# A change to a kernel

A Trainium2 kernel in raw Bass. Each change is traced through the code before it is run; then its result is given, and at the end why.

## The inputs

From the reference program:

~~~python
D_MODEL = 1024
BATCH = 1
SEQ = 512
DEPTH = 2
N_MIXERS = 2
N_POOL_LAYERS = (DEPTH + 1) // 2
N_SGU_LAYERS = DEPTH // 2
POOL_WINDOWS = (2, 4, 8, 16)
POOL_GROUPS = 4
POOL_WIDTH = D_MODEL
POOL_GROUP_DIM = POOL_WIDTH // POOL_GROUPS
SGU_CHUNK = 128
SGU_HEADS = 4
SGU_WIDTH = 2 * D_MODEL
SGU_HEAD_DIM = SGU_WIDTH // SGU_HEADS
N_EXPERTS = 64
TOP_K = 8
N_GROUPS = 8
TOPK_GROUPS = 4
EXPERT_DIM = D_MODEL // 4
SHARED_DIM = EXPERT_DIM
ROUTED_SCALE = 2.5
EXPERT_BLOCK = 128
DEEPNORM_ALPHA = (2 * DEPTH) ** 0.25
DEEPNORM_BETA = (8 * DEPTH) ** -0.25
LN_EPS = 1e-5
kernel_name = "hybrid_pool_sgu_moe_deepnorm"
_drawn_inputs = setup_inputs
def setup_inputs(seed: int = 0) -> dict:
    key = jax.random.key(seed)
    keys = iter(jax.random.split(key, 32))
    def nrm(shape, scale):
        return jax.random.normal(next(keys), shape, jnp.float32) * scale
    beta = DEEPNORM_BETA
    return {
        "x": nrm((BATCH, SEQ, D_MODEL), 1.0),
        "pool_w_in": nrm((N_POOL_LAYERS, D_MODEL, POOL_WIDTH), D_MODEL ** -0.5),
        "pool_w_grp": nrm((N_POOL_LAYERS, POOL_GROUPS, POOL_GROUP_DIM, POOL_GROUP_DIM), POOL_GROUP_DIM ** -0.5),
        "pool_scale": 1.0 + nrm((N_POOL_LAYERS, POOL_WIDTH), 0.1),
        "pool_w_out": nrm((N_POOL_LAYERS, POOL_WIDTH, D_MODEL), beta * POOL_WIDTH ** -0.5),
        "sgu_w_in": nrm((N_SGU_LAYERS, D_MODEL, 2 * SGU_WIDTH), D_MODEL ** -0.5),
        "sgu_b_in": nrm((N_SGU_LAYERS, 2 * SGU_WIDTH), 0.02),
        "sgu_ln_g": 1.0 + nrm((N_SGU_LAYERS, SGU_WIDTH), 0.1),
        "sgu_ln_b": nrm((N_SGU_LAYERS, SGU_WIDTH), 0.02),
        "sgu_w_s": nrm((N_SGU_LAYERS, SGU_HEADS, SGU_CHUNK, SGU_CHUNK), SGU_CHUNK ** -0.5),
        "sgu_b_s": 1.0 + nrm((N_SGU_LAYERS, SGU_HEADS, SGU_CHUNK), 0.1),
        "sgu_w_out": nrm((N_SGU_LAYERS, SGU_WIDTH, D_MODEL), beta * SGU_WIDTH ** -0.5),
        "ln_mix_g": 1.0 + nrm((DEPTH, D_MODEL), 0.1),
        "ln_mix_b": nrm((DEPTH, D_MODEL), 0.02),
        "moe_w_router": nrm((DEPTH, D_MODEL, N_EXPERTS), D_MODEL ** -0.5),
        "moe_router_bias": nrm((DEPTH, N_EXPERTS), 0.01),
        "moe_w_gate": nrm((DEPTH, N_EXPERTS, D_MODEL, EXPERT_DIM), D_MODEL ** -0.5),
        "moe_w_up": nrm((DEPTH, N_EXPERTS, D_MODEL, EXPERT_DIM), D_MODEL ** -0.5),
        "moe_w_down": nrm((DEPTH, N_EXPERTS, EXPERT_DIM, D_MODEL), beta * EXPERT_DIM ** -0.5),
        "moe_sh_gate": nrm((DEPTH, D_MODEL, SHARED_DIM), D_MODEL ** -0.5),
        "moe_sh_up": nrm((DEPTH, D_MODEL, SHARED_DIM), D_MODEL ** -0.5),
        "moe_sh_down": nrm((DEPTH, SHARED_DIM, D_MODEL), beta * SHARED_DIM ** -0.5),
        "ln_ffn_g": 1.0 + nrm((DEPTH, D_MODEL), 0.1),
        "ln_ffn_b": nrm((DEPTH, D_MODEL), 0.02),
    }
def setup_inputs(seed=0):
    import zlib
    import numpy as np
    out = dict(_drawn_inputs(seed))
    spreads = {}
    factors = {'sgu_b_in': 3.479, 'sgu_ln_b': 4.292}
    for name, (base, spread) in spreads.items():
        noise = np.random.default_rng([zlib.crc32(name.encode()), seed]).standard_normal(out[name].shape)
        drawn = base * np.exp(spread * noise) if base else spread * noise
        out[name] = __import__('jax').numpy.asarray(drawn.astype(out[name].dtype))
    for name, factor in factors.items():
        out[name] = (out[name] * factor).astype(out[name].dtype)
    return out
~~~

## The kernel

This version passes the check below. Parts that the changes do not touch are left out, as marked.

~~~python
from contextlib import ExitStack
import concourse.bass as bass
from concourse import mybir
ALU = mybir.AluOpType
ACT = mybir.ActivationFunctionType
AX = mybir.AxisListType
F32 = mybir.dt.float32
F32R = mybir.dt.float32r
U32 = mybir.dt.uint32
I32 = mybir.dt.int32
P = 128
BANK = 512
CAP = 112
RING = 12
SIZES = (64, 80, CAP)
AHEAD = 5
ROWS = 4
WAYS = 4
LATE = 4096
COLS = 4
LN_EPS = 1e-5
ROUTED_SCALE = 2.5
WINDOWS = (2, 4, 8, 16)
def count(i, r, div=1, mul=1):
    return i * (mul // div) + mul * (r // div)
def wait(eng, sem, value):
    if isinstance(value, int) and value <= 0:
        return
    eng.wait_ge(sem, value)
def hybrid_trunk(nc, x, pool_w_in, pool_w_grp, pool_scale, pool_w_out, sgu_w_in, sgu_b_in, sgu_ln_g, sgu_ln_b,
                 sgu_w_s, sgu_b_s, sgu_w_out, ln_mix_g, ln_mix_b, moe_w_router, moe_router_bias, moe_w_gate,
                 moe_w_up, moe_w_down, moe_sh_gate, moe_sh_up, moe_sh_down, ln_ffn_g, ln_ffn_b, out):
    _, S, D = x.shape
    DEPTH, E, _, F = moe_w_gate.shape
    T = S // P
    K = D // P
    J = F // P
    TOP = 8
    NG = 8
    EG = E // NG
    TOPG = 4
    SW = sgu_w_in.shape[2] // 2
    KS = SW // P
    HEADS = sgu_w_s.shape[1]
    ALPHA = (2 * DEPTH) ** 0.25
    HALF = D // 2
    SH = S // 2
    PASSES = -(-S // CAP)
    assert D == 1024 and S == 512 and F == 256 and E == 64 and SW == 2048 and RING == 3 * WAYS
    UNIT = 2 * D
    LAG = 4
    LAST_BODY = (E - AHEAD) // WAYS
    RAW = (3, 4, 5, 0, 1, 2)
    RAW_UNITS = (4 + 1 + 4, 8 + 8 + 8)
    GROUP_UNIT = 4
    OUT_UNITS = (4, 8)
    SPLITS = (8, 24)
    raw_at, moe_base, loaded = {}, [], [0] * RING
    for l in range(DEPTH):
        for m in range(RAW_UNITS[l]):
            loaded[RAW[m % len(RAW)]] += 1
            raw_at[l, m] = RAW[m % len(RAW)], 16 * loaded[RAW[m % len(RAW)]]
        moe_base.append(list(loaded))
        for u in range(3 * (E + 1)):
            loaded[u % RING] += 1
    split_units = [(l, m) for l in range(DEPTH) for m in range(RAW_UNITS[l]) if (l, m) != (0, GROUP_UNIT)]
    split_no = {unit: n for n, unit in enumerate(split_units)}
    x1_dram = [nc.dram_tensor(f"mixed_rows_{l}", [S, D], F32, kind="Internal").ap() for l in range(DEPTH)]
    picked_dram = [nc.dram_tensor(f"picked_rows_{l}", [S * TOP, D], F32, kind="Internal").ap() for l in range(DEPTH)]
    with ExitStack() as ctx:
        def sb(name, shape, dt=F32):
            return ctx.enter_context(nc.sbuf_tensor(name, shape, dt))
        def sem(name):
            return ctx.enter_context(nc.semaphore(name))
        ps = [ctx.enter_context(nc.psum_tensor(f"ps{i}", [P, BANK], F32)) for i in range(8)]
        def alias(name, at, shape):
            return nc.alloc_sbuf_tensor_at(name, shape, F32R, offset=at)
        def next_place():
            return -(-nc.sbuf_base // 32) * 32
        ring_at = next_place()
        ring = sb("ring", [P, RING, UNIT])
        x_tok = sb("x_tok", [P, T, D])
        xT_at = next_place()
        xT = sb("xT", [P, K, S])
        ident = sb("ident", [P, P])
        before = sb("before", [P, P])
        ones = sb("ones", [P, P])
        lower = sb("lower", [P, NG, NG])
        tok_id = sb("tok_id", [P, T])
        tok_row = sb("tok_row", [P, T])
        wr = sb("wr", [P, DEPTH, K, E])
        rb = sb("rb", [P, DEPTH, E])
        scale_col = sb("scale_col", [P, K])
        sgu_cols = sb("sgu_cols", [P, 3, KS])
        token_idx = [sb(f"token_idx{i}", [P, 1], U32) for i in range(WAYS)]
        row_idx = [sb(f"row_idx{i}", [P, 1], U32) for i in range(WAYS)]
        eps = sb("eps", [P, 1])
        stats = sb("stats", [P, T, 4, 6])
        mv = sb("mv", [P, T, 2])
        std = sb("std", [P, T])
        rstd = sb("rstd", [P, T])
        counts_i = sb("counts_i", [P, E], I32)
        most_i = sb("most_i", [P, 1], I32)
        WORK = 18432
        work_at = next_place()
        work = sb("work", [P, WORK])
        def area(at, *dims):
            n = 1
            for d in dims:
                n *= d
            assert at + n <= WORK
            v = work[:, at:at + n]
            if len(dims) == 2:
                v = v.rearrange("p (a b) -> p a b", a=dims[0])
            if len(dims) == 3:
                v = v.rearrange("p (a b c) -> p a b c", a=dims[0], b=dims[1])
            return v, at + n
        gain_shift, end = area(0, 2, D)
        ZP = 16 + S
        z_pad, at = area(end, 2, ZP)
        win_a, at = area(at, ZP)
        win_b, at = area(at, ZP)
        pooled, at = area(at, K, S)
        yT_at, at = at, at + 2 * K * S
        edge, at = area(at, len(WINDOWS), 16)
        v_tok, at = area(0, T, SW)
        gT, at = area(at, KS, S)
        v_bias, at = area(at, 2, 256)
        wsT, at = area(at, HEADS, P)
        ws_sum, at = area(at, HEADS, P)
        bs_row, at = area(at, HEADS, P)
        gain_late, _ = area(at - 2 * D, 2, D)
        ws_raw, _ = area(T * SW, HEADS, P)
        xg, at = area(end, WAYS, D)
        xgT, at = area(at, 2, K, CAP)
        sil, at = area(at, 2, J * CAP)
        hT_at = at
        hT, at = area(at, 2, J, CAP)
        hT_low_at, at = at, at + 2 * J * CAP
        y_at = at
        y_sb, at = area(at, WAYS, D)
        onehot_at, at = at, at + 2 * T * CAP
        slot_no, at = area(at, CAP)
        table_at, at = at, at + T * E * COLS
        posm, at = area(at, T, E)
        sh_sil, at = area(at, J, S)
        sh_hT, at = area(at, J, S)
        slots, at = area(at, E * 3)
        assert 2 * WAYS >= 2 * ROWS
        rows = [v[:, 2 * n:2 * n + 2, :].rearrange("p k d -> p (k d)") for v in (xg, y_sb) for n in range(WAYS // 2)]
        end_rows = y_at + WAYS * D
        scores, r_at = area(y_at, T, E)
        biased, r_at = area(r_at, T, E)
        top2, r_at = area(r_at, T * NG, 8)
        gscore, r_at = area(r_at, T, NG)
        g_gt, r_at = area(r_at, T, NG, NG)
        g_eq, r_at = area(r_at, T, NG, NG)
        g_rank, r_at = area(r_at, T, NG)
        g_sel, r_at = area(r_at, T, NG)
        g_pen, r_at = area(r_at, T, NG)
        masked, r_at = area(r_at, T, E)
        top8, r_at = area(r_at, T, 8)
        taken, r_at = area(r_at, T, E)
        chosen, r_at = area(r_at, T, E)
        cum_a, r_at = area(r_at, T, E)
        cum_b, r_at = area(r_at, T, E)
        gsum, r_at = area(r_at, T)
        grec, r_at = area(r_at, T)
        most, r_at = area(r_at, 1)
        assert r_at <= end_rows
        xT_high = alias("xT_high", xT_at, [P, K, S])
        xT_low = alias("xT_low", ring_at + 4 * UNIT * 6, [P, K, S])
        w_high = [alias(f"w_high{i}", ring_at + 4 * UNIT * (8 + 2 * i), [P, UNIT]) for i in range(2)]
        w_low = [alias(f"w_low{i}", ring_at + 4 * UNIT * (9 + 2 * i), [P, UNIT]) for i in range(2)]
        yT_high = alias("yT_high", work_at + 4 * yT_at, [P, K, S])
        yT_low = alias("yT_low", work_at + 4 * (yT_at + K * S), [P, K, S])
        gT_high = alias("gT_high", work_at + 4 * T * SW, [P, KS, S])
        gT_low = alias("gT_low", work_at, [P, T, SW])
        onehot = alias("onehot", work_at + 4 * onehot_at, [P, 2, T, CAP])
        table = alias("table", work_at + 4 * table_at, [P, T, E * COLS])
        hT_high = alias("hT_high", work_at + 4 * hT_at, [P, 2, J, CAP])
        hT_low = alias("hT_low", work_at + 4 * hT_low_at, [P, 2, J, CAP])
        down_high = alias("down_high", xT_at, [P, 2, UNIT])
        down_low = alias("down_low", ring_at, [P, RING, UNIT])
        landed = [sem(f"landed{i}") for i in range(RING)]
        consts = sem("consts")
        const_step = sem("const_step")
        small = sem("small")
        rows_used = sem("rows_used")
        rows_summed = sem("rows_summed")
        gain_in = sem("gain_in")
        dve_step = sem("dve_step")
        act_step = sem("act_step")
        out_stored = sem("out_stored")
        carrier = sem("carrier")
        high_ok, low_ok = sem("high_ok"), sem("low_ok")
        out_used = sem("out_used")
        z_ps, z_sb, pooled_ok, grp_ps, grp_hi, grp_sb = map(sem, ("z_ps", "z_sb", "pooled_ok", "grp_ps", "grp_hi", "grp_sb"))
        bias_in = [sem("bias_in0"), sem("bias_in1")]
        v_ps, v_add, v_sb, v_var, v_std, v_ok = map(sem, ("v_ps", "v_add", "v_sb", "v_var", "v_std", "v_ok"))
        ws_in, ws_cut, ws_ps, ws_ok, wsum_ps, wsum_ok = map(sem, ("ws_in", "ws_cut", "ws_ps", "ws_ok", "wsum_ps", "wsum_ok"))
        u_ps, u_sb, sp_ps, gated_ok = map(sem, ("u_ps", "u_sb", "sp_ps", "gated_ok"))
        names = ("mix_ps mix_res "
                 "x1_stored table_ok shg_ps sh_sil_ok sh_h_ok shy_ps base_ok "
                 "o_w o_onehot o_idx_ps o_idx o_gath o_gathered o_t o_xgt_a o_xgt_b o_h o_silu o_hok o_y o_ya o_yb o_scat o_scattered o_done").split()
        L = [{n: sem(f"{n}_{l}") for n in names} for l in range(DEPTH)]
        onehot_ok, idx_ps, idx_ok, t_ps, xgt_a, xgt_b, h_ps, silu_ok, h_ok, y_ps, ya, yb = map(
            sem, ("onehot_ok", "idx_ps", "idx_ok", "t_ps", "xgt_a", "xgt_b", "h_ps", "silu_ok", "h_ok", "y_ps", "ya", "yb"))
        h_step, down_high_ok, down_low_ok = map(sem, ("h_step", "down_high_ok", "down_low_ok"))
        gathered = [sem(f"gathered{i}") for i in range(WAYS)]
        scattered = [sem(f"scattered{i}") for i in range(WAYS)]
        rows_in = [sem(f"rows_in{i}") for i in range(ROWS)]
        logit_ps, score_ok, chosen_ok, pos_ps, slots_ok, zeroed = map(
            sem, ("logit_ps", "score_ok", "chosen_ok", "pos_ps", "slots_ok", "zeroed"))
        norm_var, norm_std, norm_done = map(sem, ("norm_var", "norm_std", "norm_done"))
        x_turned, xT_a, xT_b = map(sem, ("x_turned", "xT_a", "xT_b"))
        def expert_unit(l, i, r, k):
            u = 3 * (r + 1) + k
            place = u % RING
            return place, i * 4 + 16 * (moe_base[l][place] + u // RING + 1)
        def turn_bank(q, t):
            return (2 * (t % 2), 0, 6, 0)[q]
        def v_no(u, t):
            return 2 * t + u if u < 2 else u * T + t
        def gain_of(q):
            return gain_late if q == 2 else gain_shift
        def wait_split_used(eng, n):
            l, m = split_units[n]
            q = m - (RAW_UNITS[l] - OUT_UNITS[l])
            if q >= OUT_UNITS[l] - 2:
                eng.wait_ge(L[l]["mix_ps"], 2 * T)
            elif q >= 0:
                eng.wait_ge(out_used, l * (OUT_UNITS[0] - 2) + q + 1)
            elif l == 0:
                eng.wait_ge(z_ps, 2 * m + 2)
            elif m < 8:
                eng.wait_ge(v_ps, v_no(m, T - 1) + 1)
            else:
                eng.wait_ge(u_ps, 2 * (m - 8) + 2)
        def nth(l, i, r):
            return count(i, r) + l * E
        def uses(l, i, r):
            return count(i, r, WAYS, 16) + 16 + l * 16 * (E // WAYS)
        def wait_scattered(eng, l):
            for b in range(WAYS):
                eng.wait_ge(scattered[b], 16 * (E // WAYS) * (l + 1))
        def gate_up_view(place):
            return ring[:, place, :].rearrange("p (c f) -> p c f", c=K)
        def down_view(place):
            return ring[:, place, :].rearrange("p (j d) -> p j d", j=J)
        block = ctx.enter_context(nc.Block())
        @block.sync
        def _(sp):
            def mixer_sources(l):
                if l == 0:
                    for u in range(4):
                        yield "w", pool_w_in[0][:, u * 256:(u + 1) * 256].rearrange("(p c) f -> p c f", c=K)
                    yield "w", pool_w_grp[0].rearrange("g (k p) d -> p (g k) d", p=P)
                    for u in range(4):
                        yield "r", pool_w_out[0][u * 256:(u + 1) * 256, :].rearrange("(k p) d -> p k d", p=P)
                else:
                    for u in list(range(8, 16)) + list(range(8)):
                        yield "w", sgu_w_in[0][:, u * 256:(u + 1) * 256].rearrange("(p c) f -> p c f", c=K)
                    for u in range(8):
                        yield "r", sgu_w_out[0][u * 256:(u + 1) * 256, :].rearrange("(k p) d -> p k d", p=P)
            def wait_raw_used(l, m):
                if (l, m) == (0, GROUP_UNIT):
                    sp.wait_ge(grp_ps, K)
                else:
                    sp.wait_ge(low_ok, split_no[l, m] + 1)
            def last_raw(l, place):
                return max(m for m in range(RAW_UNITS[l]) if raw_at[l, m][0] == place)
            def load(l, i, r, k, w):
                place, _ = expert_unit(l, 0, r, k)
                src = w[l, bass.ds(count(i, r), 1)].rearrange("o (p c) f -> p (o c f)", p=P)
                sp.dma_start(ring[:, place, :], src).then_inc(landed[place], 16)
            def load_gate_up(l, i, r):
                wait(sp, h_ps, nth(l, i, r) - WAYS + 1)
                load(l, i, r, 0, moe_w_gate)
                load(l, i, r, 1, moe_w_up)
            def load_down(l, i, r):
                wait(sp, y_ps, nth(l, i, r) - WAYS + 1)
                load(l, i, r, 2, moe_w_down)
            def load_rows(l):
                wait_scattered(sp, l)
                sp.wait_ge(L[l]["o_done"], 1)
                picks = picked_dram[l].rearrange("(t p k) d -> t p (k d)", t=T, k=TOP)
                for n in range(T * TOP // 2):
                    if n >= ROWS:
                        used = 2 * (l * T + n // ROWS - 1) + n % ROWS % 2 + 1
                        sp.wait_ge(rows_summed if n % ROWS < 2 else rows_used, used)
                    half = n % (TOP // 2)
                    sp.dma_start(rows[n % ROWS], picks[n // (TOP // 2), :, half * 2 * D:(half + 1) * 2 * D]
                                 ).then_inc(rows_in[n % ROWS], 16)
            EARLY = 3
            for l in range(DEPTH):
                s = L[l]
                for m, (kind, src) in enumerate(mixer_sources(l)):
                    if l > 0 and m == EARLY:
                        load_rows(l - 1)
                    place = raw_at[l, m][0]
                    if m >= len(RAW):
                        wait_raw_used(l, m - len(RAW))
                    elif l > 0:
                        sp.wait_ge(y_ps if place % 3 == 2 else h_ps, l * E - (WAYS - 1 if place >= 3 else 0))
                    dst = ring[:, place, :].rearrange("p (c f) -> p c f", c=K if kind == "w" else 2)
                    sp.dma_start(dst, src).then_inc(landed[place], 16)
                    if l == 0 and m == 0:
                        for t in range(T):
                            sp.dma_start(x_tok[:, t, :], x[0, t * P:(t + 1) * P, :]).then_inc(rows_in[t], 16)
                for k, w in enumerate((moe_sh_gate, moe_sh_up, moe_sh_down)):
                    wait_raw_used(l, last_raw(l, k))
                    sp.dma_start(ring[:, k, :].rearrange("p (c f) -> p c f", c=w.shape[1] // P),
                                 w[l].rearrange("(p c) f -> p c f", p=P)).then_inc(landed[k], 16)
                for r in range(WAYS):
                    for k, w in enumerate((moe_w_gate, moe_w_up, moe_w_down)):
                        place = expert_unit(l, 0, r, k)[0]
                        if r == 0:
                            wait_raw_used(l, last_raw(l, place))
                        elif place < 3:
                            sp.wait_ge(s["shy_ps"] if k == 2 else s["shg_ps"], 2 * T if k == 2 else k + 3)
                        elif place < 8:
                            sp.wait_ge(z_ps if l == 0 else u_ps, K if l == 0 else KS)
                        else:
                            sp.wait_ge(s["mix_ps"], 2 * T)
                        load(l, 0, r, k, w)
                load_gate_up(l, 0, WAYS)
                with sp.Fori(1, E // WAYS - 1) as body:
                    i = body * WAYS
                    for r in range(WAYS):
                        load_down(l, i, r)
                        load_gate_up(l, i, r + 1)
                for r in range(E - WAYS, E):
                    load_down(l, 0, r)
                    if r + 1 < E:
                        load_gate_up(l, 0, r + 1)
                sp.wait_ge(s["table_ok"], 2)
                n_most = sp.value_load(most_i[0:1, 0:1], min_val=0, max_val=S)
                with sp.If(n_most > CAP):
                    sp.wait_ge(y_ps, E * (l + 1))
# ... lines 341 to 360 left out
        def _(pool):
# ... lines 362 to 386 left out
            def load_gain_shift(q, g, b):
                pool.dma_start(gain_of(q)[:, 0, :], g.partition_broadcast(P)).then_inc(gain_in, 16)
                pool.dma_start(gain_of(q)[:, 1, :], b.partition_broadcast(P)).then_inc(gain_in, 16)
            def by_size(l, i, r, move, sizes=SIZES, n_e=None):
                if n_e is None:
                    n_e = pool.value_load(counts_i[0:1, bass.ds(count(i, r), 1)], min_val=0, max_val=S)
                if len(sizes) == 1:
                    move(sizes[0])
                    return
                with pool.If(n_e > sizes[0]):
                    by_size(l, i, r, move, sizes[1:], n_e)
                with pool.Else():
                    move(sizes[0])
            def gather(l, i, r):
                g, b = nth(l, i, r), r % WAYS
                pool.wait_ge(idx_ok, g + 1)
                wait(pool, t_ps, g - WAYS + 1)
                pool.sem_inc(carrier, 1)
                def move(n):
                    pool.indirect_dma_start(
                        out=xg[0:n, b, :], out_offset=None, in_=x1_dram[l][:, :],
                        in_offset=bass.IndirectOffsetOnAxis(ap=token_idx[b][0:n, :], axis=0),
                        bounds_check=last_token, oob_is_err=False).then_inc(gathered[b], 16)
                by_size(l, i, r, move)
            def scatter(l, i, r):
                g, b = nth(l, i, r), r % WAYS
                pool.wait_ge(ya, g + 1)
                pool.wait_ge(yb, g + 1)
                pool.sem_inc(carrier, 1)
                def move(n):
                    pool.indirect_dma_start(
                        out=picked_dram[l][:, :],
                        out_offset=bass.IndirectOffsetOnAxis(ap=row_idx[b][0:n, :], axis=0),
                        in_=y_sb[0:n, b, :], in_offset=None,
                        bounds_check=last_row, oob_is_err=False).then_inc(scattered[b], 16)
                by_size(l, i, r, move)
# ... lines 423 to 502 left out
        def _(act):
            sc = nc.scalar
            chain = [0]
            def link(ins):
                chain[0] += 1
                ins.then_inc(act_step, 1)
                act.wait_ge(act_step, chain[0])
            SMALL_ALL = 16 * (5 + DEPTH)
            def turn(q, tiles=range(T)):
                for t in tiles:
                    act.wait_ge(x_turned, q * T + t + 1)
                    for half in range(2 if q % 2 == 0 else 1):
                        dst = xT_high if q % 2 == 0 else xT
                        m = sc.activation(dst[:, 4 * half:4 * half + 4, t * P:(t + 1) * P],
                                          ps[turn_bank(q, t) + half][:, :].rearrange("p (c n) -> p c n", c=4), ACT.Copy)
                    m.then_inc(xT_a, 1)
            def split_high(n):
                place, there = raw_at[split_units[n]]
                act.wait_ge(landed[place], there)
                if n >= 2:
                    wait_split_used(act, n - 2)
                sc.activation(w_high[n % 2][:, :], ring[:, place, :], ACT.Copy).then_inc(high_ok, 1)
            def norm(q, tiles=range(T)):
                for t in tiles:
                    act.wait_ge(norm_var, q * T + t + 1)
                    if q == 0 and t == 0:
                        act.wait_ge(consts, 11)
                    sc.activation(std[:, t:t + 1], mv[:, t, 1:2], ACT.Sqrt, bias=eps[:, 0:1]).then_inc(norm_std, 1)
            def split_down_high(l, i, r):
                g = nth(l, i, r)
                place, there = expert_unit(l, i, r, 2)
                act.wait_ge(landed[place], there)
                wait(act, y_ps, g - 1)
                sc.activation(down_high[:, r % 2, :], ring[:, place, :], ACT.Copy).then_inc(down_high_ok, 1)
            def silu(l, i, r):
                g = nth(l, i, r)
                act.wait_ge(h_ps, g + 1)
                wait(act, h_ok, g - 1)
                sc.activation(sil[:, r % 2, :], ps[r % 2][:, 0:J * CAP], ACT.Silu).then_inc(silu_ok, 1)
            def xgt_half(l, i, r):
                g = nth(l, i, r)
                act.wait_ge(t_ps, g + 1)
                wait(act, h_ps, g - 1)
                sc.activation(xgT[:, r % 2, 0:4, :], ps[4][:, 0:4 * CAP].rearrange("p (c n) -> p c n", c=4),
                              ACT.Copy).then_inc(xgt_a, 1)
            def y_half(l, i, r):
                g, b = nth(l, i, r), r % WAYS
                act.wait_ge(y_ps, g + 1)
                act.wait_ge(idx_ok, g + 1)
                wait(act, scattered[b], uses(l, i, r) - 16)
                act.sem_inc(carrier, 1)
                sc.activation(y_sb[0:CAP, b, 0:HALF], ps[2][0:CAP, :], ACT.Copy,
                              scale=slots[0:CAP, bass.ds(count(i, r) * 3 + 2, 1)]).then_inc(ya, 1)
# ... lines 556 to 571 left out
                    def y_high(jd):
                        act.wait_ge(grp_ps, jd + 1)
                        sc.activation(yT_high[:, jd, :], ps[4 + jd % 2][:, :], ACT.Copy,
                                      scale=scale_col[:, jd:jd + 1]).then_inc(grp_hi, 1)
# ... lines 576 to 598 left out
                    def gelu(u, t):
                        act.wait_ge(v_add, v_no(u, t) + 1)
                        blk = v_tok[:, t, u * 256:(u + 1) * 256]
                        sc.activation(blk, blk, ACT.Gelu_apprx_tanh).then_inc(v_sb, 1)
# ... lines 603 to 688 left out
        def _(dve):
            ve = nc.vector
            chain = [0]
            def link(ins):
                chain[0] += 1
                ins.then_inc(dve_step, 1)
                dve.wait_ge(dve_step, chain[0])
            def turn(q, tiles=range(T)):
                for t in tiles:
                    banks = [ps[turn_bank(q, t) + half][:, :].rearrange("p (c n) -> p c n", c=4) for half in range(2)]
                    dve.wait_ge(x_turned, q * T + t + 1)
                    if q % 2:
                        ve.tensor_copy(xT[:, 4:8, t * P:(t + 1) * P], banks[1]).then_inc(xT_b, 1)
                        continue
                    dve.wait_ge(xT_a, q * T + t + 1)
                    for half in range(2):
                        at = (slice(None), slice(4 * half, 4 * half + 4), slice(t * P, (t + 1) * P))
                        m = ve.tensor_tensor(xT_low[at], banks[half], xT_high[at].bitcast(F32), ALU.subtract)
                    m.then_inc(xT_b, 1)
            def split_low(n):
                place, there = raw_at[split_units[n]]
                dve.wait_ge(landed[place], there)
                dve.wait_ge(high_ok, n + 1)
                ve.tensor_tensor(w_low[n % 2][:, :], ring[:, place, :], w_high[n % 2][:, :].bitcast(F32),
                                 ALU.subtract).then_inc(low_ok, 1)
            def norm_stats(q, t):
                for h in range(2):
                    link(ve.bn_stats(stats[:, t, h, :], x_tok[:, t, h * HALF:(h + 1) * HALF]))
                ve.bn_aggr(mv[:, t, :], stats[:, t, 0:2, :].rearrange("p a b -> p (a b)")).then_inc(norm_var, 1)
            def norm_apply(q, t):
                dve.wait_ge(norm_std, q * T + t + 1)
                link(ve.reciprocal(rstd[:, t:t + 1], std[:, t:t + 1]))
                xt = x_tok[:, t, :]
                if t == 0:
                    dve.wait_ge(gain_in, 32 * (q + 1))
                link(ve.scalar_tensor_tensor(out=xt, in0=xt, scalar=mv[:, t, 0:1], in1=gain_of(q)[:, 0, :],
                                             op0=ALU.subtract, op1=ALU.mult))
                ve.scalar_tensor_tensor(out=xt, in0=xt, scalar=rstd[:, t:t + 1], in1=gain_of(q)[:, 1, :],
                                        op0=ALU.mult, op1=ALU.add).then_inc(norm_done, 1)
            def onehot_of(l, i, r):
                g = nth(l, i, r)
                wait(dve, idx_ps, g - 1)
                ve.tensor_tensor(onehot[:, r % 2, :, :], slot_no.unsqueeze(1).to_broadcast([P, T, CAP]),
                                 posm[:, :, bass.ds(count(i, r), 1)].to_broadcast([P, T, CAP]), ALU.is_equal
                                 ).then_inc(onehot_ok, 1)
            def indices(l, i, r):
                g = nth(l, i, r)
                dve.wait_ge(idx_ps, g + 1)
                wait(dve, t_ps, g - WAYS + 1)
                ve.tensor_scalar(token_idx[r % WAYS][0:CAP, :], ps[6][0:CAP, 0:1], float(LATE), None, ALU.add)
                ve.tensor_copy(slots[0:CAP, bass.ds(count(i, r) * 3, 2)], ps[6][0:CAP, 0:2])
                ve.tensor_reduce(slots[0:CAP, bass.ds(count(i, r) * 3 + 2, 1)], ps[6][0:CAP, 2:4], axis=AX.X,
                                 op=ALU.add).then_inc(idx_ok, 1)
            def product(l, i, r):
                g = nth(l, i, r)
                dve.wait_ge(silu_ok, g + 1)
                wait(dve, y_ps, g - 1)
                h = sil[:, r % 2, :]
                high, low = [v[:, r % 2, :, :].rearrange("p j n -> p (j n)") for v in (hT_high, hT_low)]
                ve.tensor_tensor(h, h, ps[r % 2][:, J * CAP:2 * J * CAP], ALU.mult).then_inc(h_step, 1)
                dve.wait_ge(h_step, 2 * g + 1)
                ve.tensor_copy(high, h).then_inc(h_step, 1)
                dve.wait_ge(h_step, 2 * g + 2)
                ve.tensor_tensor(low, h, high.bitcast(F32), ALU.subtract).then_inc(h_ok, 1)
            def split_down_low(l, i, r):
                place, _ = expert_unit(l, 0, r, 2)
                dve.wait_ge(down_high_ok, nth(l, i, r) + 1)
                ve.tensor_tensor(down_low[:, place, :], ring[:, place, :], down_high[:, r % 2, :].bitcast(F32),
                                 ALU.subtract).then_inc(down_low_ok, 1)
            def xgt_half(l, i, r):
                g = nth(l, i, r)
                dve.wait_ge(t_ps, g + 1)
                wait(dve, h_ps, g - 1)
                ve.tensor_copy(xgT[:, r % 2, 4:8, :],
                               ps[5][:, 0:4 * CAP].rearrange("p (c n) -> p c n", c=4)).then_inc(xgt_b, 1)
            def y_half(l, i, r):
                g, e, b = nth(l, i, r), count(i, r), r % WAYS
                dve.wait_ge(idx_ok, g + 1)
                wait(dve, scattered[b], uses(l, i, r) - 16)
                ve.tensor_scalar(row_idx[b][0:CAP, :], slots[0:CAP, bass.ds(e * 3 + 1, 1)], float(LATE), None, ALU.add)
                dve.wait_ge(y_ps, g + 1)
                ve.tensor_scalar(y_sb[0:CAP, b, HALF:D], ps[3][0:CAP, :], slots[0:CAP, bass.ds(e * 3 + 2, 1)], None,
                                 ALU.mult).then_inc(yb, 1)
            def route(l):
# ... lines 773 to 775 left out
                for t in range(T):
                    for g in range(NG):
                        m = ve.max(top2[:, t * NG + g, :], biased[:, t, g * EG:(g + 1) * EG])
                link(m)
                link(ve.tensor_tensor(gscore.rearrange("p t g -> p (t g)"), top2[:, :, 0], top2[:, :, 1], ALU.add))
# ... lines 781 to 793 left out
                for t in range(T):
                    m = ve.max(top8[:, t, :], masked[:, t, :])
                link(m)
                for t in range(T):
# ... lines 798 to 821 left out
            def place_tokens(l):
                s = L[l]
                dve.wait_ge(pos_ps, l + 1)
                flat = posm.rearrange("p t e -> p (t e)")
                link(ve.scalar_tensor_tensor(out=flat, in0=ps[3][:, 0:T * E], scalar=1.0,
                                             in1=chosen.rearrange("p t e -> p (t e)"), op0=ALU.add, op1=ALU.mult))
                link(ve.tensor_scalar(flat, flat, -1.0, None, ALU.add))
                link(ve.reduce_max(most, ps[3][:, T * E:(T + 1) * E], axis=AX.X))
                ve.tensor_copy(most_i[:, :], most).then_inc(s["table_ok"], 1)
                ve.tensor_copy(counts_i[:, :], ps[3][:, T * E:(T + 1) * E]).then_inc(s["table_ok"], 1)
            dve.wait_ge(consts, 11)
            link(ve.reciprocal(edge, edge))
            for g, w in enumerate(WINDOWS):
                m = ve.tensor_scalar(edge[:, g, :], edge[:, g, :], 1.0 / w, float(w), ALU.max, ALU.mult)
            link(m)
            for l in range(DEPTH):
# ... lines 838 to 842 left out
                    def y_low(jd):
                        dve.wait_ge(grp_hi, jd + 1)
                        ve.scalar_tensor_tensor(out=yT_low[:, jd, :], in0=ps[4 + jd % 2][:, :],
                                                scalar=scale_col[:, jd:jd + 1], in1=yT_high[:, jd, :].bitcast(F32),
                                                op0=ALU.mult, op1=ALU.subtract).then_inc(grp_sb, 1)
# ... lines 848 to 870 left out
                else:
                    def add_bias(u, t):
                        dve.wait_ge(v_ps, v_no(max(u, 1), t) + 1)
                        ve.tensor_tensor(v_tok[:, t, u * 256:(u + 1) * 256], ps[t][:, u % 2 * 256:(u % 2 + 1) * 256],
                                         v_bias[:, u % 2, :], ALU.add).then_inc(v_add, 1)
# ... lines 876 to 949 left out
                def add_shared():
                    dve.wait_ge(s["x1_stored"], 16 * T)
                    for t in range(T):
                        for h in range(2):
                            dve.wait_ge(s["shy_ps"], 2 * t + h + 1)
                            xt = x_tok[:, t, h * HALF:(h + 1) * HALF]
                            m = ve.scalar_tensor_tensor(out=xt, in0=xt, scalar=ALPHA, in1=ps[2 * (t % 2) + h][:, :],
                                                        op0=ALU.mult, op1=ALU.add)
                            m.then_inc(s["base_ok"], 1)
# ... lines 959 to 1079 left out
            def split_unit(l, m):
                n = split_no[l, m]
                pe.wait_ge(low_ok, n + 1)
                return w_high[n % 2], w_low[n % 2]
            def product3(out, left, right, first, last):
                te.matmul(out, left[0], right[0], start=first, stop=False)
                te.matmul(out, left[0], right[1], start=False, stop=False)
                return te.matmul(out, left[1], right[0], start=False, stop=last)
            def by_column(halves, at):
                return [w[:, :].rearrange("p (c f) -> p c f", c=K)[:, at[0], at[1]] for w in halves]
            def x_part(c, tokens):
                return xT_high[:, c, tokens], xT_low[:, c, tokens]
            def shared_unit(l, k):
                place, there = expert_unit(l, 0, -1, k)
                pe.wait_ge(landed[place], there)
                return place
            def token_list(l, i, r):
                g = nth(l, i, r)
                pe.wait_ge(onehot_ok, g + 1)
                wait(pe, idx_ok, g)
                for t in range(T):
                    m = te.matmul(ps[6][0:CAP, 0:COLS], onehot[:, r % 2, t, :],
                                  table[:, t, bass.ds(count(i, r) * COLS, COLS)],
                                  start=(t == 0), stop=(t == T - 1))
                m.then_inc(idx_ps, 1)
            def turn_rows(l, i, r):
                g, b = nth(l, i, r), r % WAYS
                pe.wait_ge(gathered[b], uses(l, i, r))
                wait(pe, xgt_a, g)
                wait(pe, xgt_b, g)
                for c in range(K):
                    m = te.transpose(ps[4 + c // 4][:, (c % 4) * CAP:(c % 4 + 1) * CAP],
                                     xg[0:CAP, b, bass.ds(c, P, step=K)], ident[0:CAP, 0:CAP])
                m.then_inc(t_ps, 1)
# ... lines 1114 to 1141 left out
            def sum_rows(l, t):
                g = l * T + t
                if t > 0:
                    pe.wait_ge(norm_var, (2 * l + 1) * T + t)
                for k in range(2):
                    pe.wait_ge(rows_in[k], 16 * (g + 2))
                    for pick in range(2):
                        for h in range(2):
                            m = te.matmul(ps[4 + h][:, :], ident[:, :],
                                          rows[k][:, pick * D + h * HALF:pick * D + (h + 1) * HALF],
                                          start=(k == 0 and pick == 0), stop=(k == 1 and pick == 1))
                    m.then_inc(rows_summed, 1)
            def v_product(u, t):
                w = split_unit(1, u)
                if u >= 2:
                    pe.wait_ge(v_add, v_no(u - 1, t) + 1)
                for c in range(K):
                    m = product3(ps[t][:, u % 2 * 256:(u % 2 + 1) * 256], x_part(c, slice(t * P, (t + 1) * P)),
                                 by_column(w, (c, slice(0, 256))), c == 0, c == K - 1)
                m.then_inc(v_ps, 1)
# ... lines 1162 to 1212 left out
                    def spatial(j):
                        h = j * HEADS // KS
                        if j == 0:
                            pe.wait_ge(v_ok, T)
                            pe.wait_ge(wsum_ok, 1)
                        if j >= 2:
                            pe.wait_ge(gated_ok, j - 1)
                        for t in range(T):
                            m = te.matmul(ps[6 + j % 2][:, t * P:(t + 1) * P], v_tok[:, t, j * P:(j + 1) * P],
                                          wsT[:, h, :], start=True, stop=True)
                        m.then_inc(sp_ps, 1)
# ... lines 1224 to 1236 left out
                def mixed(k, t):
                    if l == 0:
                        return yT_high[:, k, t * P:(t + 1) * P], yT_low[:, k, t * P:(t + 1) * P]
                    return gT_high[:, k, t * P:(t + 1) * P], gT_low[:, t, k * P:(k + 1) * P]
                def out_product(q, w, t, h):
                    for kk in range(2):
                        k = 2 * q + kk
                        cols = slice(kk * D + h * HALF, kk * D + (h + 1) * HALF)
                        m = product3(ps[2 * t + h][:, :], mixed(k, t), (w[0][:, cols], w[1][:, cols]),
                                     k == 0, k == 2 * OUT_UNITS[l] - 1)
                    return m
# ... lines 1248 to 1274 left out
                def router(t):
                    if t == 0:
                        pe.wait_ge(s["mix_res"], 3)
                    for c in range(K):
                        m = te.matmul(ps[2][:, t * E:(t + 1) * E], xT[:, c, t * P:(t + 1) * P], wr[:, l, c, :],
                                      start=(c == 0), stop=(c == K - 1))
                    m.then_inc(logit_ps, 1)
                def shared_gate_up(half, k):
                    pe.wait_ge(s["mix_res"], 6 + 2 * half)
                    w = gate_up_view(shared_unit(l, k))
                    for j in range(J):
                        for c in range(K):
                            m = te.matmul(ps[4 + 2 * half + k][:, j * SH:(j + 1) * SH], w[:, c, bass.ds(j, P, step=J)],
                                          xT[:, c, half * SH:(half + 1) * SH], start=(c == 0), stop=(c == K - 1))
                    m.then_inc(s["shg_ps"], 1)
# ... lines 1290 to 1304 left out
                def shared_down():
                    w = down_view(shared_unit(l, 2))
                    for t in range(T):
                        for h in range(2):
                            n = 2 * t + h
                            if n >= 4:
                                pe.wait_ge(s["base_ok"], n - 3)
                            for j in range(J):
                                m = te.matmul(ps[2 * (t % 2) + h][:, :], sh_hT[:, j, t * P:(t + 1) * P],
                                              w[:, j, h * HALF:(h + 1) * HALF], start=(j == 0), stop=(j == J - 1))
                            m.then_inc(s["shy_ps"], 1)
                    pe.wait_ge(s["base_ok"], 2 * T)
# ... lines 1317 to 1391 left out
_INS = ["x", "pool_w_in", "pool_w_grp", "pool_scale", "pool_w_out", "sgu_w_in", "sgu_b_in", "sgu_ln_g", "sgu_ln_b",
        "sgu_w_s", "sgu_b_s", "sgu_w_out", "ln_mix_g", "ln_mix_b", "moe_w_router", "moe_router_bias", "moe_w_gate",
        "moe_w_up", "moe_w_down", "moe_sh_gate", "moe_sh_up", "moe_sh_down", "ln_ffn_g", "ln_ffn_b"]
def kernel(**inputs):
# ... lines 1396 to 1401 left out
    for name in _INS:
        a = _np.ascontiguousarray(inputs[name])
        arrays[f"in_{name}_dram"] = a
        args.append(nc.dram_tensor(f"in_{name}_dram", a.shape, _mybir.dt.from_np(a.dtype), kind="ExternalInput").ap())
    args.append(nc.dram_tensor("out_0_dram", tuple(inputs["x"].shape), _mybir.dt.float32, kind="ExternalOutput").ap())
# ... lines 1407 to 1410 left out
~~~

## The check

Each version is built for the chip and then run in the instruction-level simulator with its race detector on. The run must end, and the outputs must be finite and agree with the reference within bounds. A version can fail by a data race, a semaphore race, a deadlock, NaN or inf, wrong values, a read of memory that it has not written, or a refusal by the build. The simulator fills memory that was never written with NaN and refuses most reads of bytes that still belong to an earlier tile.

## Change 1, to the kernel above

~~~diff
--- before.py
+++ after.py
@@ -10,9 +10,9 @@
 I32 = mybir.dt.int32
 P = 128
 BANK = 512
-CAP = 112
+CAP = 80
 RING = 12
-SIZES = (64, 80, CAP)
+SIZES = (64, CAP)
 AHEAD = 5
 ROWS = 4
 WAYS = 4
~~~

### Trace

1. Diff, one hunk of two altered lines. `CAP = 112` becomes 80: `PASSES`, `xgT`, `sil`, `hT`, `hT_low`, `onehot`, `slot_no`, every `[0:CAP]` slice, the column offsets in `ps[0]`, `ps[1]`, `ps[4]`, `ps[5]`, and every `work` address after `xgT`. `SIZES` becomes (64, 80): the branches in `by_size`.

2. Slots per expert. There are 512*8 = 4096 picks over 64 experts, 64 on average, so some expert can well exceed 80. Are the excess picks lost? `PASSES = -(-S // CAP)` becomes 7 (was 5), 7*80 = 560 >= 512, and `with sp.If(n_most > CAP):` guards an extra path with its own `o_` semaphores. `most` is reduced from the real counts. The threshold follows the constant. Most of the body of that path is left out, so its correctness at seven passes cannot be closed from a printed line.

3. Sizes. `by_size` for n_e = 60 moves 64; for 70, `n_e > 64` leads to `sizes[1:] = (80,)`, which moves 80; for 100 it also moves 80. The last size equals `CAP`, so no filled slot below 80 is left out, and each branch increments `gathered[b]` or `scattered[b]` once by 16. `uses(0, 0, 0)` = 16 and `uses(0, 0, 4)` = 32; the last use in a layer is 256. Counts stay.

4. Rows not gathered. After a move of 64, `te.transpose` reads `xg[0:CAP, b, ...]`, rows 64 to 79 included. Are those bytes written? Padded indices become `LATE` = 4096 and are skipped by the bounds check, so even the larger move can leave rows. A `zeroed` semaphore exists, but the memset lies in left-out lines. `xg` itself stays at words 2048 to 6144, and the rows read are a subset of the former 112.

5. PSUM and operands. `ps[4 + c // 4]` takes 4*80 = 320 columns of 512. `ps[r % 2]` serves gate at 0:160 and up at 160:320. `silu` reads 0:`J * CAP`, `product` the next 160. No bank is crossed. The Trainium skill keeps a matmul output within one 2 KiB bank; 320 fp32 are 1280 bytes. Partition starts are all 0, and `ident[0:80, 0:80]` matches the transposed input of 80 partitions.

6. New map of `work`: `xgT` 6144-7424, `sil` -7744, `hT` -8064, `hT_low` -8384, `y_sb` -12480, `onehot` -13120, `slot_no` -13200, `table` -14224, `posm` -14480, `sh_sil` -15504, `sh_hT` -16528, `slots` -16720. Below 18432. Routing scratch needs 3017 words after `y_at`, under the 4096 of `assert r_at <= end_rows`. Aliases take `hT_at`, `onehot_at`, `table_at` from the same sums, so they move along; each offset is a multiple of 32 bytes.

7. Layer 0 overlaps. `yT` spans 8256 to 16448, `edge` to 16512. `sh_hT` now meets `yT_low` and `edge`; formerly `sh_sil` did. The writes need shared matmuls, which wait on `mix_res` 6 and 8 and follow the mixer matmuls on the tensor queue, whose matmuls complete in program order by the skill. `slots` at 16528 stays clear of `edge`.

8. Layer 1: `gain_late` is 16384-18432. `sh_hT` meets it at 16384-16528 only, which is j = 1, tokens 368 to 511, the second half. Formerly the overlap was larger.

9. `ws_raw` is fixed at 8192-8704. Formerly it met `sil` and `hT`; now it meets `hT_low` and the first 320 words of `y_sb`. `rows[2]` begins at 8384 and receives `picks` through `load_rows(0)`, behind `o_done`, while layer 1 starts. Could the load of `ws_raw` run beside it? The waits in front of that load and its reads are left out. This is a possible race without a printed line for or against. `v_tok` ending at 8192 meets `hT` and `hT_low`, whose readers finish before the layer-0 sum that feeds the normalized input.

10. Forecast: no certain fault in the printed lines. The riskiest access is `ws_raw` against `rows[2]`, a data race if its load is ordered only after the experts; second is the extra path, probably taken now. The guard `n_most > CAP` covers the picks, and a pass is slightly favoured.

Verdict before the run: it passes the check (chance of passing: 54 in 100).

### Result

The version failed with a data race.

~~~text
RaceCondition: Single-core race (core 0)
WRITE(work) without proper synchronization with prior op WRITE(work) that updates ws_in to 16, but this WRITE only waited on ws_in >= 0. Both are SDMA packets (numbered per (queue, engine) ring, over the whole run, in the order their producers registered them): prior is packets on SWDGE queue 0 (qPoolDynamic) engines 0,1,2,3,4,5,6,7,8,9,10,11,12,13,14,15 (#148 on engine 0); current is packets on HWDGE queue of SP (qSPDynamicHW) engines 0,1,2,3,4,5,6,7,8,9,10,11,12,13,14,15 (#216 on engine 0): different DMA queues, and nothing but a waited semaphore orders packets across queues. Remedy: wait th [cut]
Prior Instruction I-1394 :  PL DMACopy wait:S[scattered3]>=256 out=[dt.float32@work_set+8192:[[18432, 128], [128, 4], [1, 128]]] in=[dt.float32@in_sgu_w_s_dram_set:[[128, 128], [16384, 4], [1, 128]]] queue=qPoolDynamic mode=Copy oob_is_err=True cce_op=AluOpType.bypass single_packet=False ant_dge_precooked=False  update:S[ws_in]+=16
Current Instruction I-266 :  SP DMACopy out=[dt.float32@work_set+8384:[[18432, 128], [1, 2048]]] in=[dt.float32@picked_rows_0_set+4096:[[8192, 128], [1, 2048]]] queue=qSPDynamicHW mode=Copy oob_is_err=True cce_op=AluOpType.bypass single_packet=False ant_dge_precooked=True  update:S[rows_in2]+=16
~~~

## Trying a fix

Step 9 found it: the prior write at `work_set+8192` is `ws_raw`; the current one, `rows_in2` at 8384, is `rows[2]`. `CAP = 80` lowered `y_at` below 8704. Starting `y_sb` after `ws_raw` restores disjoint writes. The remedy text is cut.

~~~diff
--- before.py
+++ after.py
@@ -131,5 +131,5 @@
         bs_row, at = area(at, HEADS, P)
         gain_late, _ = area(at - 2 * D, 2, D)
-        ws_raw, _ = area(T * SW, HEADS, P)
+        ws_raw, ws_end = area(T * SW, HEADS, P)
         xg, at = area(end, WAYS, D)
         xgT, at = area(at, 2, K, CAP)
@@ -138,4 +138,5 @@
         hT, at = area(at, 2, J, CAP)
         hT_low_at, at = at, at + 2 * J * CAP
+        at = max(at, ws_end)
         y_at = at
         y_sb, at = area(at, WAYS, D)
~~~

`y_sb` becomes 8704 to 12800, so `rows[2]` and `rows[3]` miss `ws_raw`, which now meets only `hT_low` and padding. Later areas shift by 320 words; `slots` ends at 17040, below 18432, and the routing scratch still fits. No count changes. The risks are `slots` meeting `v_bias` and `wsT`, whose load order is partly left out, and the extra path at seven passes. The original layout already reused such places, so passing is favoured. Chance of passing: 81 in 100.

The patched version passed the check.

The run confirms that separate words for `y_sb` and `ws_raw` end the reported race; the patched version was not run on a chip. The patch cures the fault: it adds no wait, keeps both loads free to overlap and keeps the change whole, giving up 320 words of `work`. "now meets only `hT_low` and padding" is false: by address `ws_raw` also meets `pooled`, `yT_high` and `gT`. The risk named for `slots` rested on left-out lines.

## Why change 1 failed

Before the change disjoint bytes protected the pair: `y_at` was 9280, 576 words past the end of `ws_raw`. A chip would be exposed too: the DMA page of the Trainium skill says that nothing orders DMAs across the 16 engines and that the completion semaphore is the ordering available. Either the picked rows or the spatial weights could be damaged (not run).

The trace in hindsight. Step 9 reached the exact pair and asked the right question, but treated it as having no printed line for or against. The waits of `load_rows` were printed: `wait_scattered(sp, l)`, `sp.wait_ge(L[l]["o_done"], 1)`, and then waits only under `if n >= ROWS:`, which `n = 2` does not reach. None of them is on `ws_in` or `ws_cut`. Some earlier lines of the SP program are left out, and the message settles them: the write "only waited on ws_in >= 0". The old addresses showed that the passing kernel needed no such order. The trace compared old `ws_raw` with `sil` and `hT` but did not draw this consequence. Step 10 then called the access the riskiest and still favoured a pass, as if an unseen wait might cover a brand-new overlap.

Step 6 also miscounts the routing scratch: it is 2729 words, not 3017, which still fits 4096. Step 8 omits that `slots`, 16528 to 16720, also lies inside `gain_late`; it did so at the old size too. The extra path ranked second in step 10 has the same `CAP` in the patched version, and that version passed.

To carry over. When a size constant shifts buffers past a view at a fixed offset, list the pairs that overlap only after the change and, for each, look for a wait that puts the last use of one before the first write of the other; either order will do, but an order the old layout never needed is likely absent.
